# A change to a kernel

A Trainium2 kernel in Tile. Each change is traced through the code before it is run; then its result is given, and at the end why.

## The inputs

From the reference program:

~~~python
D_MODEL = 2048
BATCH = 1
SEQ = 512
DEPTH = 1
DEC_BATCH = 8
DEC_SEQ = 1
PAST_LEN = 4096
PAGE_SIZE = 128
MIX_WIDTH = D_MODEL
DN_WIDTH = MIX_WIDTH // 2
DN_HEADS = 8
DN_HEAD_DIM = DN_WIDTH // DN_HEADS
CONV_W = 4
CHUNK = 64
POOL_WIDTH = MIX_WIDTH - DN_WIDTH
POOL_WINDOWS = (2, 4, 8, 16)
N_POOL_GROUPS = len(POOL_WINDOWS)
POOL_GROUP = POOL_WIDTH // N_POOL_GROUPS
POOL_BUF = max(POOL_WINDOWS) - 1
D_FF = -(-8 * D_MODEL // (3 * 256)) * 256
IN_COLS = 4 * DN_WIDTH + 2 * DN_HEADS + POOL_WIDTH
EPS = 1e-6
kernel_name = "hymba_gdn_pool_decoder_step"
_drawn_inputs = setup_inputs
def setup_inputs(seed: int = 0) -> dict:
    key = jax.random.key(seed)
    ks = jax.random.split(key, 20)
    f32 = jnp.float32
    def nrm(k, shape, scale):
        return jax.random.normal(k, shape, f32) * scale
    x_prompt = nrm(ks[0], (BATCH, SEQ, D_MODEL), 1.0)
    x_sample = nrm(ks[1], (DEC_BATCH, DEC_SEQ, D_MODEL), 1.0)
    state_delta = nrm(ks[2], (DEPTH, DEC_BATCH, DN_HEADS, DN_HEAD_DIM, DN_HEAD_DIM), DN_HEAD_DIM ** -0.5)
    state_conv = nrm(ks[3], (DEPTH, DEC_BATCH, CONV_W - 1, 3 * DN_WIDTH), 1.0)
    state_pool = nrm(ks[4], (DEPTH, DEC_BATCH, POOL_BUF, POOL_WIDTH), 1.0)
    norm_mix = 1.0 + nrm(ks[5], (DEPTH, D_MODEL), 0.02)
    w_in = nrm(ks[6], (DEPTH, D_MODEL, IN_COLS), D_MODEL ** -0.5)
    conv_w = nrm(ks[7], (DEPTH, CONV_W, 3 * DN_WIDTH), CONV_W ** -0.5)
    a_log = jnp.log(jax.random.uniform(ks[8], (DEPTH, DN_HEADS), f32, 1.0, 16.0))
    dt = jnp.exp(jax.random.uniform(ks[9], (DEPTH, DN_HEADS), f32, math.log(1e-3), math.log(1e-1)))
    dt_bias = dt + jnp.log(-jnp.expm1(-dt))
    dn_norm = 1.0 + nrm(ks[10], (DEPTH, DN_HEAD_DIM), 0.02)
    w_pool = nrm(ks[11], (DEPTH, N_POOL_GROUPS, POOL_GROUP, POOL_GROUP), POOL_GROUP ** -0.5)
    pool_scale = 1.0 + nrm(ks[12], (DEPTH, POOL_WIDTH), 0.1)
    w_out = nrm(ks[13], (DEPTH, MIX_WIDTH, D_MODEL), (2 * DEPTH * MIX_WIDTH) ** -0.5)
    norm_ffn = 1.0 + nrm(ks[14], (DEPTH, D_MODEL), 0.02)
    w_gate_up = nrm(ks[15], (DEPTH, D_MODEL, 2 * D_FF), D_MODEL ** -0.5)
    w_down = nrm(ks[16], (DEPTH, D_FF, D_MODEL), (2 * DEPTH * D_FF) ** -0.5)
    norm_final = 1.0 + nrm(ks[17], (D_MODEL,), 0.02)
    return {"x_prompt": x_prompt, "x_sample": x_sample,
            "state_delta": state_delta, "state_conv": state_conv, "state_pool": state_pool,
            "norm_mix": norm_mix, "w_in": w_in, "conv_w": conv_w, "a_log": a_log,
            "dt_bias": dt_bias, "dn_norm": dn_norm, "w_pool": w_pool, "pool_scale": pool_scale,
            "w_out": w_out, "norm_ffn": norm_ffn, "w_gate_up": w_gate_up, "w_down": w_down,
            "norm_final": norm_final}
def setup_inputs(seed=0):
    import zlib
    import numpy as np
    out = dict(_drawn_inputs(seed))
    spreads = {}
    factors = {'dn_norm': 8.0, 'norm_ffn': 5.457, 'norm_final': 2.816}
    for name, (base, spread) in spreads.items():
        noise = np.random.default_rng([zlib.crc32(name.encode()), seed]).standard_normal(out[name].shape)
        drawn = base * np.exp(spread * noise) if base else spread * noise
        out[name] = __import__('jax').numpy.asarray(drawn.astype(out[name].dtype))
    for name, factor in factors.items():
        out[name] = (out[name] * factor).astype(out[name].dtype)
    return out
~~~

## The kernel

This version passes the check below. Parts that the changes do not touch are left out, as marked.

~~~python
from contextlib import ExitStack
import concourse.bass as bass
import concourse.tile as tile
from concourse import mybir
from concourse._compat import with_exitstack
from concourse.masks import make_identity
F32 = mybir.dt.float32
F32R = mybir.dt.float32r
I32 = mybir.dt.int32
AF = mybir.ActivationFunctionType
ALU = mybir.AluOpType
AX = mybir.AxisListType
PSUM = bass.MemoryType.PSUM
DRAM = bass.MemoryType.DRAM
P = 128
D = 2048
KT = D // P
NB = 8
SEQ = 512
NTOK = NB + SEQ
H = 8
# ... lines 22 to 26 left out
CHUNKS = ((0, 264), (264, 520))
HALF = NTOK // 2
FP = FT // 2
SIZES = (7, 7, 8)
HG = 8
BUFS = {
# ... lines 33 to 35 left out
SKEW = 3
AHEAD = 2000
class Weave:
    def __init__(self):
        self.tracks, self.wait, self.now = ([], []), [0, 0], 0
    def add(self, task, track=0, delay=0):
        self.tracks[track].append((task, self.now + delay))
    def step(self):
        self.now += 1
        for i, tasks in enumerate(self.tracks):
            self.wait[i] -= 1
            while tasks and self.wait[i] <= 0 and self.now >= tasks[0][1]:
                n = next(tasks[0][0], None)
                if n is None:
                    tasks.pop(0)
                else:
                    self.wait[i] = n
# ... lines 53 to 56 left out
def decoder_kernel(ctx, tc, x_prompt, x_sample, state_delta, state_conv, state_pool, norm_mix, w_in,
# ... lines 58 to 61 left out
    te, act, dve, pool, sp = nc.tensor, nc.scalar, nc.vector, nc.gpsimd, nc.sync
    const = ctx.enter_context(tc.tile_pool(name="const", bufs=1))
    dram = ctx.enter_context(tc.tile_pool(name="dram", bufs=1, space=DRAM))
    ps_mm = ctx.enter_context(tc.tile_pool(name="ps_mm", bufs=3, space=PSUM))
    ps_dn = ctx.enter_context(tc.tile_pool(name="ps_dn", bufs=5, space=PSUM))
    wpl = ctx.enter_context(tc.tile_pool(name="wpl", bufs=3))
    xs_ = ExitStack()
    xpl = xs_.enter_context(tc.tile_pool(name="xpl", bufs=1))
    mpl = ctx.enter_context(tc.tile_pool(name="mpl", bufs=1, side="right"))
    c1s = ExitStack()
    c1 = c1s.enter_context(tc.tile_pool(name="c1", bufs=1, side="right"))
    def pst():
        return ps_dn.tile([P, 512], F32, tag="dn", name="dn")
    ident = const.tile([P, P], F32, name="ident")
# ... lines 76 to 101 left out
    xh = xpl.tile([P, KT, NTOK], F32R, name="xh")
    xl = xpl.tile([P, KT, NTOK], F32R, name="xl")
    mixa = mpl.tile([P, 8, NTOK], F32, name="mixa")
    mixb = mpl.tile([P, 8, NTOK], F32, name="mixb")
    mix = [mixa[:, k, :] for k in range(8)] + [mixb[:, k, :] for k in range(8)]
    xhk = [xh[:, k, :] for k in range(KT)]
    xlk = [xl[:, k, :] for k in range(KT)]
    xs_d = dram.tile([KT, P, NTOK], F32, name="xs_d")
    h_d = dram.tile([KT, P, NTOK], F32, name="h_d")
    a_d = dram.tile([FP, P, 8, HALF], F32, name="a_d")
    weave = Weave()
    def granule(view, k0, n, mcols, parts=None):
        raw = wpl.tile([P, HG * P], F32, tag="raw", name="raw")
        hi = wpl.tile([P, HG * P], F32R, tag="hi", name="hi")
        lo = wpl.tile([P, HG * P], F32R, tag="lo", name="lo")
        f = n * mcols
        def load():
            sp.dma_start(raw[:, :f].rearrange("p (k c) -> p k c", k=n), view[:, k0:k0 + n, :])
        def cut(eng):
            if eng is act:
                act.copy(hi[:, :f], raw[:, :f])
            else:
                dve.tensor_tensor(lo[:, :f], raw[:, :f], hi[:, :f].bitcast(F32), op=ALU.subtract)
        if parts is None:
            with tc.high_priority(offset=AHEAD):
                load()
                cut(act)
                cut(dve)
        else:
            parts.append((load, cut))
        return (hi[:, :f].rearrange("p (k c) -> p k c", k=n),
                lo[:, :f].rearrange("p (k c) -> p k c", k=n))
    def weights(view, K, parts=None):
        ng = -(-K // HG)
        sizes = [K // ng + (1 if i < K % ng else 0) for i in range(ng)]
        out = []
        k0 = 0
        for n in sizes:
            hi, lo = granule(view, k0, n, P, parts)
            for j in range(n):
                out.append((hi[:, j, :], lo[:, j, :]))
            k0 += n
        return out
    def accumulators():
        return [ps_mm.tile([P, c1 - c0], F32, tag="mm", name="mm") for c0, c1 in CHUNKS]
    def step(acc, w, hi, lo, ci, k):
        c0, c1 = CHUNKS[ci]
        wh, wl = w[k]
# ... lines 150 to 165 stand in the diff
                step(acc, w, hi, lo, 1, i - skew)
                if i < K + skew - 1:
                    weave.step()
        finish(1)
        weave.step()
    def split(hi, lo, src):
        act.copy(hi, src)
        dve.tensor_tensor(lo, src, hi.bitcast(F32), op=ALU.subtract)
    def part(hk, half, k0=0, k1=8):
        return (mixa, mixb)[hk][:, k0:k1, HALF * half:HALF * half + HALF]
    def subtract(dst, a, b, eng=dve):
        n = dst.shape[1]
        for r in (slice(0, n // 2), slice(n // 2, n)):
            eng.tensor_tensor(dst[:, r, :], a[:, r, :], b[:, r, :], op=ALU.subtract)
    def mixed(k0, k1):
        b11, t1, b21, b22 = (part(hk, half, k0, k1) for hk in range(2) for half in range(2))
        subtract(b22, b22, t1)
        subtract(b21, b21, b22)
        subtract(t1, b22, b11, pool)
    def pow_mhalf(out, src):
        n = src.shape[0]
        pool.tensor_tensor(out, src, mhalf[:n, :src.shape[1]], op=ALU.pow)
# ... lines 188 to 194 left out
    def win_view(c0):
        return w_in[0].rearrange("(k p) c -> p k c", p=P)[:, :, c0:c0 + P]
    prm = const.tile([P, 160], F32, name="prm")
    wba_raw = c1.tile([P, KT, 16], F32, name="wba_raw")
    wba = c1.tile([P, KT, 32], F32R, name="wba")
    adt = c1.tile([P, 2 * H], F32, name="adt")
    def cw(i, t):
        return prm[:, i * 24 + t:i * 24 + t + 1]
    def nmix(k):
        return prm[:, 96 + k:97 + k]
    def nffn(k):
        return prm[:, 112 + k:113 + k]
    def nfin(k):
        return prm[:, 128 + k:129 + k]
# ... lines 209 to 214 stand in the diff
        ss0 = ph0.tile([P, 10], F32, name="ss0", bufs=1)
        rs0 = ph0.tile([P, 8], F32, name="rs0", bufs=1)
        rb = ph0.tile([P, NTOK], F32, name="rb", bufs=1)
        sel = ph0.tile([P, NB], F32, name="sel", bufs=1)
        xts = [ph0.tile([P, D if ti else P], F32, name=f"xt{ti}", bufs=1) for ti in range(5)]
        def span(ti):
# ... lines 221 to 227 stand in the diff
                dve.scalar_tensor_tensor(sq, src, 1.0, src, op0=ALU.mult, op1=ALU.mult, accum_out=out)
        def roots(ti, parts=1):
            s, r = ss0[:, 2 * ti:2 * ti + 1], rs0[:, ti:ti + 1]
            if parts == 2:
                dve.tensor_tensor(s, s, ss0[:, 2 * ti + 1:2 * ti + 2], op=ALU.add)
            dve.tensor_scalar(s, s, 1.0 / D, EPS, op0=ALU.mult, op1=ALU.add)
            pow_mhalf(r, s)
        def spread(ti):
            dg = ph0.tile([P, P], F32, name="dg")
            dve.tensor_scalar(dg, ident, rs0[:, ti:ti + 1], None, op0=ALU.mult)
# ... lines 238 to 284 stand in the diff
        sp.dma_start(adt[:, 0:H], a_log[0:1, :].broadcast_to([P, H]))
        sp.dma_start(adt[:, H:2 * H], dt_bias[0:1, :].broadcast_to([P, H]))
        pool.affine_select(out=sel, in_=ones[:, 0:NB], compare_op=ALU.is_ge, fill=0.0, base=0,
# ... lines 288 to 435 stand in the diff
    HB = H * NB
    u_d = dram.tile([HB, P], F32, name="u_d")
    kns = const.tile([P, H, NB], F32, name="kns")
    sgb = const.tile([P, 2, H, NB], F32, name="sgb")
    with ExitStack() as p1:
        p1.enter_context(tc.manual_schedule(engines={mybir.EngineType.PE}))
# ... lines 442 to 448 stand in the diff
            def take(n):
                for x in tiles:
                    if x[1] + n <= x[0].shape[1]:
                        x[1] += n
                        return x[0][:, x[1] - n:x[1]]
                raise ValueError(n)
            return take
        gcs = gt.tile([P, NCH, H], F32, name="gcs")
        negc = gt.tile([P, NCH, H], F32, name="negc")
        edec = gt.tile([P, NCH, H], F32, name="edec")
        egl = gt.tile([P, NCH, H], F32, name="egl")
        btok = gt.tile([P, 5, H], F32, name="btok")
        gcr_d = dram.tile([H, SEQ], F32, name="gcr_d")
        def gates():
            take = scratch("aq", "g3")
            bas = d1tile("s0", [32, NTOK], "bas")
            for c0, c1 in CHUNKS:
                pa = pst()[:32, :c1 - c0]
                for k in range(KT):
                    te.matmul(pa, wba[:, k, :], xh[:, k, c0:c1], start=(k == 0), stop=False)
                    te.matmul(pa, wba[:, k, :], xl[:, k, c0:c1], start=False, stop=(k == KT - 1))
                    if k % 4 == 3:
                        yield 1
                dve.tensor_copy(bas[:, c0:c1], pa)
            yield 2
            pt = pst()
            for c in range(NCH):
                te.transpose(pt[:, 32 * c:32 * c + 32], bas[:, NB + P * c:NB + P * (c + 1)], ident[:32, :32])
            pt2 = pst()
            te.transpose(pt2[:NB, 0:32], bas[:, 0:NB], ident[:32, :32])
            bt2 = take(160).rearrange("p (c j) -> p c j", c=5)
            dve.memset(bt2[:, 4, :], 0.0)
            dve.tensor_copy(bt2[:, 0:4, :], pt[:, 0:128].rearrange("p (c j) -> p c j", c=4))
# ... lines 482 to 484 left out
            al, db = adt[:, 0:H], adt[:, H:2 * H]
            eb = take(5 * H).rearrange("p (c h) -> p c h", c=5)
# ... lines 487 to 490 left out
            ax = take(5 * H).rearrange("p (c h) -> p c h", c=5)
# ... lines 492 to 511 left out
            dve.scalar_tensor_tensor(gtok, ax, -1.0, al.rearrange("p (o h) -> p o h", o=1).broadcast_to([P, 5, H]),
# ... lines 513 to 526 left out
            for c in range(NCH):
                te.matmul(pr[:H, P * c:P * (c + 1)], gtok[:, c, :], triu, start=True, stop=True)
            gr = d1tile("vs", [H, SEQ], "gr")
            dve.tensor_copy(gr, pr[:H, :])
            sp.dma_start(gcr_d, gr)
            es = take(2 * H)[:NB].rearrange("p (a h) -> p a h", a=2)
            act.activation(es[:, 0, :], gtok[:NB, 4, :], AF.Exp)
            dve.tensor_copy(es[:, 1, :], btok[:NB, 4, :])
            ds_ = take(2 * H * NB)[:NB].rearrange("p (a b) -> p a b", b=NB)
            dve.tensor_tensor(ds_, es.rearrange("p a (h o) -> p (a h) o", o=1).broadcast_to([NB, 2 * H, NB]),
                              ident[:NB, :NB].rearrange("p (o b) -> p o b", o=1).broadcast_to([NB, 2 * H, NB]),
                              op=ALU.mult)
            yield 4
            pe_ = pst()
            te.matmul(pe_[:, 0:128], ones[:NB, :], ds_.rearrange("p a b -> p (a b)"), start=True, stop=True)
# ... lines 542 to 548 stand in the diff
        kqs = gt.tile([P, H, NB, 2], F32, name="kqs")
        vsm = gt.tile([P, H, NB], F32, name="vsm")
        rcnt = gt.tile([P, 4, 16], F32, name="rcnt")
        def load_rows(rows, tags):
            out = []
            r0 = 0
            for tag in tags:
                n = min(rows.shape[0] - r0, SEQ)
                if n < P:
                    nt = d1tile(tag, [P, P], "nt")
                    sp.dma_start(nt[:n, :], rows[r0:r0 + n, :])
                    out.append((r0, [nt[:n, :]]))
                else:
                    n = n // P * P
                    nt = d1tile(tag, [P, NCH, P], "nt")
                    sp.dma_start(nt[:, :n // P, :], rows[r0:r0 + n, :].rearrange("(j p) c -> p j c", p=P))
# ... lines 565 to 567 left out
        def turned(dst, pieces):
            for r0, tiles in pieces:
                pt = pst()
                n = 0
                for t in tiles:
                    m = t.shape[0]
                    te.transpose(pt[:, n:n + m], t, ident[:m, :m])
                    n += m
                dve.tensor_copy(dst[:, r0:r0 + n], pt[:, :n])
                yield 1
        def states():
# ... lines 579 to 585 left out
            for i in range(3):
                wv = prm[:, i * 24:(i + 1) * 24].rearrange("p (t o) -> p t o", o=1).broadcast_to([P, 24, NB])
# ... lines 588 to 608 left out
                dve.tensor_scalar(rcnt[:, gi, :], itf, float(2 << gi), None, op0=ALU.mult)
            sp.dma_start(nc_sample[0, :, 0:2, :], state_conv[0, :, 1:3, :])
            sp.dma_start(np_sample[0, :, 0:14, :], state_pool[0, :, 1:15, :])
        utfs = []
        for i in range(2):
            ut = gt.tile([P, 2, NCH, P], F32, name=f"utf{i}")
            pool.memset(ut, 0.0)
            utfs.append(ut)
        sck = gt.tile([P, H, 3, NCH], F32, name="sck")
        nd_d = dram.tile([H, 4, NCH, 32, 32], F32, name="nd_d")
        ud_d = dram.tile([H, 4, 2, NCH, 32, 32], F32, name="ud_d")
        def v3(a):
            return a.rearrange("p (c j) -> p c j", c=NCH)
        def bc3(a):
# ... lines 623 to 643 stand in the diff
                dve.scalar_tensor_tensor(y, ext[:, i:i + SEQ], cw(i, t), y, op0=ALU.mult, op1=ALU.add)
            act.activation(out, y, AF.Silu)
            pool.tensor_copy(ccp[:, :, t], ext[:, SEQ:SEQ + 3])
        def decay(h):
            gcb = d1tile("g3", [P, SEQ], "gcb")
            sp.dma_start(gcb, gcr_d[h:h + 1, :].broadcast_to([P, SEQ]))
            dm = d1tile("g3", [P, SEQ], "dm")
            for c in range(NCH):
                dve.scalar_tensor_tensor(dm[:, ck(c)], gcb[:, ck(c)], gcs[:, c, h:h + 1], mneg,
                                         op0=ALU.subtract, op1=ALU.min)
            act.activation(dm, dm, AF.Exp)
            return gcb, dm
        def squares(src, ss):
            junk = d1tile("junk", [P, P], "junk")
            for c in range(NCH):
                act.activation(junk, src[:, ck(c)], AF.Square, accum_out=ss[:, c:c + 1])
        def keys(h):
            kT, nn = mixb[:, h % 4, 0:SEQ], mixb[:, 4 + h % 4, 0:SEQ]
            kd = kds[h] = d1tile("kd", [P, SEQ], "kd")
# ... lines 663 to 667 left out
            for c in range(NCH):
                te.transpose(ktp[:, ck(c)], kT[:, ck(c)], ident)
# ... lines 670 to 807 left out
        def sample_norms():
# ... lines 809 to 817 left out
            kk, qq = kqs[:, :, :, 0], kqs[:, :, :, 1]
            sq = take(192).rearrange("p (a h b) -> p a h b", a=3, h=H)
# ... lines 820 to 877 left out
        def conv_out():
            for half in range(2):
                pt = pst()
# ... lines 881 to 887 left out
            pt = pst()
# ... lines 889 to 892 left out
        def z_tile(h):
            w = weights(win_view(3072 + h * P), KT)
            def evict(ci, c0, c1, acc):
                act.activation(mix[h][:, c0:c1], acc, AF.Silu)
            product(w, xhk, xlk, evict)
        wpv = w_pool[0].rearrange("g (k p) c -> p g k c", p=P)
        def pool_tile(t, operands):
# ... lines 900 to 904 left out
            def evict(ci, c0, c1, acc):
                if ci == 0:
                    act.copy(pe0[:, 15:15 + 256], acc[:, NB:264])
                    act.copy(pcs[:, :, t], acc[:, 0:NB])
                else:
                    act.copy(pe0[:, 15 + 256:15 + 512], acc)
# ... lines 911 to 914 left out
            while d < win:
                lo = 15 - (win - 2 * d)
# ... lines 917 to 922 left out
            dve.scalar_tensor_tensor(pw[:, NB:NTOK], cur[:, 15:527], 1.0 / win, pe0[:, 15:527],
                                     op0=ALU.mult, op1=ALU.subtract)
            dve.tensor_tensor(pw[:, 0:NB], spv[:, :, t], pcs[:, :, t], op=ALU.add)
            dve.scalar_tensor_tensor(pw[:, 0:NB], pw[:, 0:NB], 1.0 / win, pcs[:, :, t],
                                     op0=ALU.mult, op1=ALU.subtract)
            hi, lo = operands(t)
            split(hi, lo, pw)
        def pool_mix(gi, dh, dl):
            hi, lo = granule(wpv[:, gi], 0, 2, 256)
            yield 1
            for mo in range(2):
                w = [(hi[:, k, mo * P:(mo + 1) * P], lo[:, k, mo * P:(mo + 1) * P]) for k in range(2)]
                m = 8 + 2 * gi + mo
                for ci, (c0, c1) in enumerate(CHUNKS):
                    acc = {ci: pst()[:, :c1 - c0]}
                    for k in range(2):
                        step(acc, w, dh, dl, ci, k)
                    with tc.high_priority(offset=AHEAD):
                        act.activation(mix[m][:, c0:c1], acc[ci], AF.Copy, scale=pscale(m - 8))
                    yield 1
        def pool_out():
            pt = pst()
            te.transpose(pt[:64, 0:P], pcs.rearrange("p b t -> p (b t)"), ident)
            st = d1tile("st", [P, P], "st")
            dve.tensor_copy(st[:64, :], pt[:64, 0:P])
# ... lines 948 to 950 left out
            pt = pst()
            te.transpose(pt[:120, 0:P], pcp.rearrange("p j t -> p (j t)"), ident)
            st = d1tile("st", [P, P], "st")
            dve.tensor_copy(st[:120, :], pt[:120, 0:P])
            sp.dma_start(np_prompt[0, 0].rearrange("j (t p) -> (j t) p", p=P), st[:120, :])
        def qv_tiles(h):
            utf = utfs[h % 2].rearrange("p a c j -> p (a c) j")
            for q in range(4):
                r = slice(32 * q, 32 * q + 32)
                sp.dma_start(utf[r, :, r], ud_d[h, q].rearrange("a c s j -> s (a c) j"))
            qT = d1tile("s0", [P, SEQ], "qT")
            qkv_tile(0, h, qT)
            vT = d1tile("s2", [P, SEQ], "vT")
            qkv_tile(2, h, vT)
            weave.add(delta(h, qT, vT), 0, 1)
        kds = {}
# ... lines 967 to 973 stand in the diff
                weave.add(keys(h), 1, 16)
            weave.add(eliminate(b), 1)
            for h in range(4 * b, 4 * b + 4):
                z_tile(h)
            for h in range(4 * b, 4 * b + 4):
                qv_tiles(h)
        weave.add(conv_out())
        weave.add(sample_norms())
        for h in range(H):
            weave.add(sample_product(h))
        weave.add(sample_out())
        splits = {}
        def operands(t):
            gi = t // 2
            if gi not in splits:
                tags = ("ext", "ext") if gi == 3 else (("aq", "vs"), ("qts", "xt_"))[gi % 2]
# ... lines 990 to 999 left out
        subtract(part(0, 1), part(0, 1), part(0, 0))
        for k in order[:14]:
            split(xhk[k], xlk[k], mix[k])
        w = weights(w_out[0].rearrange("(k p) c -> p k c", p=P)[:, :, 8 * P:9 * P], KT)
        acc_out = [ps_mm.tile([P, HALF], F32, tag="mm", name="mm") for _ in range(3)]
        def step_out(i, half):
            k = order[i]
            (wh, wl), c = w[k], slice(HALF * half, HALF * half + HALF)
            acc = acc_out[2 if half else k // 8]
            start, stop = i == 0 or not half and i == 8, i == KT - 1 or not half and i == 7
            te.matmul(acc, wh, xhk[k][:, c], start=start, stop=False)
            te.matmul(acc, wh, xlk[k][:, c], start=False, stop=False)
            te.matmul(acc, wl, xhk[k][:, c], start=False, stop=stop)
        for i in range(KT + SKEW):
            if i == 14:
                weave.finish(1)
                for k in order[14:]:
                    split(xhk[k], xlk[k], mix[k])
            if i < KT:
                step_out(i, 0)
            if i >= SKEW:
                step_out(i - SKEW, 1)
# ... lines 1022 to 1027 stand in the diff
        return stack, stack.enter_context(tc.tile_pool(name=name, bufs=bufs, side=side, reuse_waits="tile"))
    f12s, f12 = stacked("f12", side="right")
    def form_tiles(pool_, name):
        return tuple(pool_.tile([P, 8, HALF], F32R, name=name + x) for x in "hl")
    b11, b21 = form_tiles(f12, "b11"), form_tiles(f12, "b21")
    p2as, p2a = stacked("p2a", side="right")
    sqa = p2a.tile([P, NTOK], F32, name="sqa")
    rb2 = p2a.tile([P, NTOK], F32, name="rb2")
    sc0s, sc0 = stacked("sc0", side="right")
    t4s, t4p = stacked("t4p", side="right")
    p2s, p2 = stacked("p2", side="right")
    cm = p2.tile([P, 3, HALF], F32, name="cmo")
    wov = w_out[0].rearrange("(k p) c -> p k c", p=P)
    forms = {"B11": (xh[:, 0:8, 0:HALF], xl[:, 0:8, 0:HALF]), "B21": (xh[:, 8:16, 0:HALF], xl[:, 8:16, 0:HALF]),
             "B22": (xh[:, 8:16, HALF:], xl[:, 8:16, HALF:]), "T1": (xh[:, 0:8, HALF:], xl[:, 0:8, HALF:]),
# ... lines 1043 to 1048 left out
    fb = mixb.rearrange("p k c -> p (k c)")
    quarters = mixa[:, 0:4, :].rearrange("p k c -> p (k c)").rearrange("p (q c) -> p q c", q=8)
    rows = [mix[m] for m in (4, 5, 10, 11, 12, 13, 14, 15)]
    def load_raw(src, t=None):
        if t is None:
            t = wpl.tile([P, HG * P], F32, tag="raw", name="raw")
        t = t[:, :src.shape[1] * P]
        sp.dma_start(t.rearrange("p (k c) -> p k c", c=P), src)
        return t
    def cut_raw(raw, pool_=wpl):
        n = raw.shape[1]
        hi = pool_.tile([P, HG * P], F32R, tag="hi", name="hi")[:, :n]
        lo = pool_.tile([P, HG * P], F32R, tag="lo", name="lo")[:, :n]
        act.copy(hi, raw)
        dve.tensor_tensor(lo, raw, hi.bitcast(F32), op=ALU.subtract)
        return [x.rearrange("p (k c) -> p k c", c=P) for x in (hi, lo)]
    def passes(acc, w, form, start=True, stop=True, ks=None):
        (wh, wl), (xf, xg) = w, forms[form]
        for k in ks or range(wh.shape[1]):
            te.matmul(acc, wh[:, k, :], xf[:, k, :], start=start and k == 0, stop=False)
            te.matmul(acc, wh[:, k, :], xg[:, k, :], start=False, stop=False)
            te.matmul(acc, wl[:, k, :], xf[:, k, :], start=False, stop=stop and k == wh.shape[1] - 1)
    class Pair:
        def __init__(self, view, out):
            self.view, self.out, self.raw, self.w, self.bank, self.between = view, out, {}, {}, {}, {}
        def load(self, name, t=None):
            self.raw[name] = load_raw(self.view(int(name[1]) - 1, int(name[2]) - 1), t)
        def cut(self, name, pool_=wpl):
# ... lines 1077 to 1193 left out
    def roots(half):
        pn = pst()
        for j, t0 in enumerate((0, P, HALF - P)):
            te.matmul(pn[:, 2 * j:2 * j + 2], sqa[:, HALF * half + t0:HALF * half + t0 + P], ones[:, 0:2],
                      start=True, stop=True)
        sv = p2a.tile([P, 3], F32, tag="sv", name="sv")
        rv = p2a.tile([P, 3], F32, tag="rv", name="rv")
        dve.tensor_scalar(sv, pn[:, 0:6].rearrange("p (j o) -> p j o", o=2)[:, :, 0], 1.0 / D, EPS,
                          op0=ALU.mult, op1=ALU.add)
        pow_mhalf(rv, sv)
        return rv
# ... lines 1205 to 1209 left out
    def spread(half, dg):
        pb = pst()[:, :HALF]
        te.matmul(pb, ones, dg, start=True, stop=True)
        act.copy(rb2[:, HALF * half:HALF * half + HALF], pb)
# ... lines 1214 to 1217 left out
    def normed(hk, half, k0, k1, eng=dve):
        x, rb = part(hk, half, k0, k1), rb2[:, HALF * half:HALF * half + HALF]
        eng.tensor_tensor(x, x, rb.rearrange("p (o c) -> p o c", o=1).broadcast_to([P, k1 - k0, HALF]), op=ALU.mult)
    def mix_t1(k0, k1, eng=dve):
        x = part(0, 0, k0, k1)
        eng.tensor_tensor(x, part(0, 1, k0, k1), x, op=ALU.subtract)
    def cut_form(name, src, k0=0, k1=8):
        hi, lo = forms[name]
# ... lines 1226 to 1239 left out
    def squares_out(now=False):
        while ready and (now or ready[0][1] + 1 < clock[0]):
            m, _ = ready.pop(0)
            sq = p2.tile([P, NTOK], F32, tag="sq", name="sq")
# ... lines 1244 to 1261 left out
    for k0 in (0, 6):
# ... lines 1263 to 1281 left out
    for half, c in enumerate(halves):
# ... lines 1283 to 1324 left out
        dve.tensor_tensor(x, x, acc, op=ALU.add)
    def finish(i, half, acc):
        c = slice(HALF * half, HALF * half + HALF)
        add_to(i, half, acc)
        sq = p2.tile([P, NTOK], F32, tag="sq", name="sq")[:, c]
# ... lines 1330 to 1332 left out
    for half in range(2):
# ... lines 1334 to 1420 left out
    def second(step):
        if step == 0:
            gu[2].load("A22")
            cut_form("T4", part(1, 0))
            gu[2].load("A21", fb[:, 0:1024])
        elif step == 1:
            gu[2].load("A12")
        elif step == 2:
            gu[2].cut("A11")
            gu[2].add("S3")
        elif step == 3:
            gu[2].cut("A22")
        else:
            gu[2].cut("S3")
            gu[2].add("S2")
# ... lines 1436 to 1439 left out
    def fetch(name, part_):
        n = SIZES[part_]
        staged[name] = []
        for r in range(0, n, 2):
            k = min(2, n - r)
            if part_ == 0:
                st = rows[len(spare) % len(rows)]
                spare.append(name)
            else:
                st = stage[-1][1].tile([P, NTOK], F32, tag="st", name="st", bufs=7)
            st = st.rearrange("p (k c) -> p k c", k=2)[:, 0:k, :]
            fp = sum(SIZES[:part_]) + r
            pool.dma_start(st, a_d[fp:fp + k, :, QUARTER.index(name), :].rearrange("k p c -> p k c"))
            staged[name].append((r, st))
    def fill(name, part_):
        if name not in staged:
            fetch(name, part_)
        hi, lo = forms[name]
# ... lines 1458 to 1462 left out
    def squares(now=False):
        if ready and (now or ready[0][3] < clock[0]):
            m, c0, c1, _ = ready.pop(0)
            x = mix[m][:, c0:c1]
            first = m == 2 * ORDER[0]
            sq = sq2 if first else wdp.tile([P, NTOK], F32, tag="sq", name="sq")
# ... lines 1469 to 1472 left out
    def add_up(eng=pool):
        while adding:
            sq, total = adding.pop(0)
            eng.tensor_tensor(total, total, sq, op=ALU.add)
    def down_pair(part_, mp):
        q0, q1 = sum(SIZES[:part_]), sum(SIZES[:part_ + 1])
        def out(i, half, a, b):
            m, c0 = 2 * mp + i, HALF * half
# ... lines 1481 to 1489 left out
    ORDER = (3, 2, 5, 6, 7, 4, 0, 1)
# ... lines 1491 to 1495 left out
    def turn(events, p, r21, part_=0):
        for x in events:
            if x[0] == "+":
                p.load(x[1:], r21 if x == "+A21" else None)
            elif x[0] in "A-":
                p.cut(x.strip("-"))
            elif x[0] == "S":
                p.add(x)
            elif x[0] == "<":
                fetch(x[1:], part_)
            else:
                fill(x, part_)
# ... lines 1508 to 1519 left out
    def cross(part_, last, done=None, then=None):
# ... lines 1521 to 1547 left out
    def tokens(t, r, kgs=range(4)):
# ... lines 1549 to 1551 left out
        for kg in kgs:
            pt = pst()[:NT]
# ... lines 1554 to 1629 left out
    for i, (shape, dtype) in enumerate(_OUTS):
# ... lines 1631 to 1636 left out
~~~

## The check

Each version is built for the chip and then run in the instruction-level simulator with its race detector on. The run must end, and the outputs must be finite and agree with the reference within bounds. A version can fail by a data race, a semaphore race, a deadlock, NaN or inf, wrong values, a read of memory that it has not written, or a refusal by the build. The simulator fills memory that was never written with NaN and refuses most reads of bytes that still belong to an earlier tile. Tile gives a tile its slot at its first write; tiles of one tag take their slots in the order in which the code first writes them, while other ready work may be reordered; a deadlock over slots is found when the kernel is built.

## Change 1, to the kernel above

~~~diff
--- before.py
+++ after.py
@@ -150,16 +150,15 @@
         te.matmul(acc[ci], wh, hi[k][:, c0:c1], start=(k == 0), stop=False)
         te.matmul(acc[ci], wh, lo[k][:, c0:c1], start=False, stop=False)
         te.matmul(acc[ci], wl, hi[k][:, c0:c1], start=False, stop=(k == len(w) - 1))
-    def product(w, hi, lo, evict, acc=None, done=0, skew=SKEW):
+    def product(w, hi, lo, evict, skew=SKEW):
         K = len(w)
-        acc = acc or accumulators()
+        acc = accumulators()
         def finish(ci):
             with tc.high_priority(offset=AHEAD):
                 evict(ci, *CHUNKS[ci], acc[ci])
         for i in range(K + skew):
             if i < K:
-                if i >= done:
-                    step(acc, w, hi, lo, 0, i)
+                step(acc, w, hi, lo, 0, i)
                 if i == K - 1:
                     finish(0)
             if i >= skew:
@@ -209,6 +208,19 @@
     def pscale(k):
         return prm[:, 144 + k:145 + k]
     dnw = prm[:, 152:153]
+    pres = ExitStack()
+    pre = pres.enter_context(tc.tile_pool(name="pre", bufs=1))
+    ccs = pre.tile([P, NB, 24], F32, name="ccs")
+    def columns():
+        ext = pre.tile([P, 3 + SEQ], F32, tag="ext", name="ext", bufs=2)
+        pool.memset(ext[:, 0:3], 0.0)
+        return ext
+    def to_columns(ext, t, ci, acc):
+        if ci == 0:
+            act.copy(ext[:, 3:3 + 256], acc[:, NB:264])
+            act.copy(ccs[:, :, t], acc[:, 0:NB])
+        else:
+            act.copy(ext[:, 3 + 256:3 + 512], acc)
     with tc.tile_pool(name="ph0", bufs=2) as ph0, tc.high_priority(offset=10 * AHEAD), tc.manual_schedule():
         pr1 = ph0.tile([P, P], F32, name="pr1", bufs=1)
         pr2 = ph0.tile([32, P], F32, name="pr2", bufs=1)
@@ -221,7 +233,7 @@
             return slice(NB + P * (ti - 1), NB + P * ti) if ti else slice(0, NB)
         def square_sums(ti, eng, cols=slice(0, D), j=0):
             src, out = xts[ti][:, cols], ss0[:, 2 * ti + j:2 * ti + j + 1]
-            sq = ph0.tile([P, D], mybir.dt.bfloat16, name=f"sq{j}", bufs=1)[:, :src.shape[1]]
+            sq = ph0.tile([P, D // 2 if j else D], mybir.dt.bfloat16, name=f"sq{j}", bufs=1)[:, :src.shape[1]]
             if eng is act:
                 act.activation(sq, src, AF.Square, accum_out=out)
             else:
@@ -238,47 +250,57 @@
             pb = pst()
             te.matmul(pb[:, :P], ones, dg, start=True, stop=True)
             return pb
-        def rows(ti, pb):
+        def on_all(ti, pb):
             dve.tensor_copy(rb[:, span(ti)], pb[:, :P])
         class Block:
-            def __init__(self, ti, kg):
-                self.ti, self.kg = ti, kg
-                self.half = (mixa, mixb)[kg // 2]
-                self.raw = self.half[:, 4 * (kg % 2):4 * (kg % 2) + 4, span(ti)]
-                self.hi = xh[:, 4 * kg:4 * kg + 4, span(ti)]
-                self.lo = xl[:, 4 * kg:4 * kg + 4, span(ti)]
+            def __init__(self, ci, j):
+                self.ci, self.k = ci, 2 * j
+                self.cols = slice(NB + 256 * ci, NB + 256 * ci + 256)
+                self.raw = (mixa, mixb)[j // 4][:, self.k % 8:self.k % 8 + 2, self.cols]
+                self.hi = xh[:, self.k:self.k + 2, self.cols]
+                self.lo = xl[:, self.k:self.k + 2, self.cols]
             def turn(self):
                 self.pt = pt = pst()
-                for kk in range(4):
-                    k = 4 * self.kg + kk
-                    te.transpose(pt[:, kk * P:(kk + 1) * P], xts[self.ti][:, k * P:(k + 1) * P], ident)
+                for kk in range(2):
+                    for t in range(2):
+                        c = 256 * kk + P * t
+                        te.transpose(pt[:, c:c + P], xts[1 + 2 * self.ci + t][:, (self.k + kk) * P:(self.k + kk + 1) * P],
+                                     ident)
             def fetch(self):
-                act.copy(self.raw, self.pt.rearrange("p (k c) -> p k c", k=4))
-            def norm(self):
-                self.xm = ph0.tile([P, 4, P], F32, name="xm", bufs=4)
-                for kk in range(4):
-                    dve.scalar_tensor_tensor(self.xm[:, kk, :], self.raw[:, kk, :], nmix(4 * self.kg + kk),
-                                             rb[:, span(self.ti)], op0=ALU.mult, op1=ALU.mult)
+                act.copy(self.raw, self.pt.rearrange("p (k c) -> p k c", k=2))
+            def norm(self, n=None):
+                if not n:
+                    self.xm = ph0.tile([P, 2, 256], F32, name="xm", bufs=4)
+                c = slice(0, 256) if n is None else slice(P * n, P * n + P)
+                r = slice(self.cols.start + c.start, self.cols.start + c.stop)
+                for kk in range(2):
+                    dve.scalar_tensor_tensor(self.xm[:, kk, c], self.pt[:, 256 * kk + c.start:256 * kk + c.stop],
+                                             nmix(self.k + kk), rb[:, r], op0=ALU.mult, op1=ALU.mult)
             def high(self):
                 act.copy(self.hi, self.xm)
-            def low(self, eng):
-                eng.tensor_tensor(self.lo, self.xm, self.hi.bitcast(F32), op=ALU.subtract)
+            def low(self):
+                dve.tensor_tensor(self.lo, self.xm, self.hi.bitcast(F32), op=ALU.subtract)
         def load_x(ti):
             sp.dma_start(xts[ti], x_prompt[0][P * (ti - 1):P * ti, :])
+        parts = []
+        w_first = weights(win_view(1024), KT, parts)
+        w_second = weights(win_view(1024 + P), KT // 2, parts)
+        raw3 = wpl.tile([P, HG * P], F32, tag="raw", name="raw")
+        hi3, lo3 = (ph0.tile([P, HG * P], F32R, name=f"{x}3", bufs=1) for x in ("hi", "lo"))
+        w_second += [tuple(x[:, k * P:(k + 1) * P] for x in (hi3, lo3)) for k in range(HG)]
         load_x(1)
         sp.dma_start(pr1[96:112, :], norm_mix[0].rearrange("(t p) -> t p", p=P))
         sp.dma_start(pr1[112:128, :], norm_ffn[0].rearrange("(t p) -> t p", p=P))
         sp.dma_start(pr1[0:96, :], conv_w[0].rearrange("i (t p) -> (i t) p", p=P))
+        sp.dma_start(xts[0], x_sample.rearrange("b s (k p) -> (b s k) p", p=P))
         load_x(2)
-        sp.dma_start(xts[0], x_sample.rearrange("b s (k p) -> (b s k) p", p=P))
+        parts[0][0]()
         load_x(3)
+        parts[1][0]()
         load_x(4)
+        parts[2][0]()
         sp.dma_start(wba_raw, w_in[0].rearrange("(k p) c -> p k c", p=P)[:, :, 4096:4112])
-        parts = []
-        w_first = weights(win_view(1024), KT, parts)
-        w_second = weights(win_view(1024 + P), KT, parts)
-        for load, cut in parts[:3]:
-            load()
+        sp.dma_start(raw3.rearrange("p (k c) -> p k c", k=HG), win_view(1024 + P)[:, HG:2 * HG, :])
         sp.dma_start(pr2[0:16, :], norm_final.rearrange("(t p) -> t p", p=P))
         sp.dma_start(pr2[16:24, :], pool_scale[0].rearrange("(t p) -> t p", p=P))
         sp.dma_start(pr2[24:25, :], dn_norm[0:1, :])
@@ -288,148 +310,124 @@
                            pattern=[[-KT, NB]], channel_multiplier=1)
         pool.affine_select(out=sel, in_=sel, compare_op=ALU.is_ge, fill=0.0, base=KT - 1,
                            pattern=[[KT, NB]], channel_multiplier=-1)
+        acc_first, acc_second = accumulators(), [None, None]
+        ext_first, ext_second = columns(), columns()
+        B = [Block(ci, j) for ci in range(2) for j in range(8)]
+        half = slice(0, D // 2), slice(D // 2, D)
+        def first(ci, j):
+            for k in (2 * j, 2 * j + 1):
+                step(acc_first, w_first, xhk, xlk, ci, k)
+        def second(ci, j):
+            if acc_second[ci] is None:
+                acc_second[ci] = ps_mm.tile([P, CHUNKS[ci][1] - CHUNKS[ci][0]], F32, tag="mm", name="mm")
+            for k in (2 * j, 2 * j + 1):
+                step(acc_second, w_second, xhk, xlk, ci, k)
+        def spill(kg):
+            m, r = (mixa, mixb)[kg // 2], slice(4 * (kg % 2), 4 * (kg % 2) + 4)
+            pool.dma_start(xs_d[4 * kg:4 * kg + 4].rearrange("k p c -> p k c"), m[:, r, :])
+        square_sums(1, act, half[0], 0)
+        square_sums(1, dve, half[1], 1)
         ptp = pst()
         te.transpose(ptp[:, 0:128], pr1, ident)
+        pt0 = pst()
+        te.transpose(pt0[:, 0:P], xts[0], ident)
+        roots(1, 2)
+        square_sums(0, act, slice(0, P))
         dve.tensor_copy(prm[:, 0:128], ptp[:, 0:128])
-        acc_first, acc_second = accumulators(), accumulators()
-        B = [Block(ti, kg) for ti in (1, 2) for kg in range(4)]
-        B += [Block(ti, kg) for ti, kg in ((3, 0), (3, 1), (4, 0), (4, 1), (3, 2), (4, 2), (3, 3), (4, 3))]
-        def first(ci, k0, k1):
-            for k in range(k0, k1):
-                step(acc_first, w_first, xhk, xlk, ci, k)
-        def second(ci, k0, k1):
-            for k in range(k0, k1):
-                step(acc_second, w_second, xhk, xlk, ci, k)
-        def spill(kg):
-            half, r = (mixa, mixb)[kg // 2], slice(4 * (kg % 2), 4 * (kg % 2) + 4)
-            sp.dma_start(xs_d[4 * kg:4 * kg + 4].rearrange("k p c -> p k c"), half[:, r, :])
-        square_sums(1, act, slice(0, D // 2), 0)
-        square_sums(1, dve, slice(D // 2, D), 1)
-        B[0].turn()
-        B[1].turn()
-        B[0].fetch()
-        roots(1, 2)
-        B[1].fetch()
-        square_sums(0, act, slice(0, P))
-        square_sums(2, act)
-        B[2].turn()
-        pb = spread(1)
-        rows(1, pb)
-        B[3].turn()
-        B[2].fetch()
         sb = ph0.tile([P, P], F32, name="sb", bufs=1)
         dve.tensor_scalar(sb, ones, ss0[:, 0:1], None, op0=ALU.mult)
-        B[0].norm()
-        roots(2)
         pb = pst()
         te.matmul(pb[:, :NB], sb, sel, start=True, stop=True)
+        for h in range(2):
+            act.copy((mixa, mixb)[h][:, :, 0:NB],
+                     pt0[:, 0:P].rearrange("p (b k) -> p k b", k=KT)[:, 8 * h:8 * h + 8, :])
         dve.tensor_scalar(rb[:, 0:NB], pb[:, :NB], 1.0 / D, EPS, op0=ALU.mult, op1=ALU.add)
         pow_mhalf(rb[:, 0:NB], rb[:, 0:NB])
-        B[3].fetch()
-        pt0 = pst()
-        te.transpose(pt0[:, 0:P], xts[0], ident)
-        B[4].turn()
-        B[1].norm()
+        pb1 = spread(1)
+        square_sums(2, act, half[0], 0)
+        square_sums(2, dve, half[1], 1)
+        roots(2, 2)
+        on_all(1, pb1)
+        for i in range(3):
+            B[i].turn()
+        parts[0][1](act)
+        B[0].norm(0)
+        B[0].fetch()
+        pb2 = spread(2)
+        B[1].norm(0)
+        on_all(2, pb2)
+        B[0].norm(1)
         B[0].high()
-        for half in range(2):
-            act.copy((mixa, mixb)[half][:, :, 0:NB],
-                     pt0[:, 0:P].rearrange("p (b k) -> p k b", k=KT)[:, 8 * half:8 * half + 8, :])
-        B[5].turn()
-        pb = spread(2)
-        B[4].fetch()
-        B[2].norm()
-        B[1].high()
-        B[0].low(pool)
-        B[5].fetch()
-        B[6].turn()
-        B[3].norm()
-        B[1].low(pool)
-        B[2].high()
-        rows(2, pb)
-        B[6].fetch()
-        B[7].turn()
-        B[3].high()
-        B[7].fetch()
-        B[4].norm()
-        B[3].low(pool)
-        B[2].low(dve)
-        square_sums(3, act)
-        B[5].norm()
-        parts[0][1](act)
-        B[4].high()
-        B[4].low(pool)
-        B[5].high()
-        for i in range(8, 12):
-            B[i].turn()
+        parts[0][1](dve)
+        B[1].fetch()
         xms = ph0.tile([P, KT, NB], F32, name="xms", bufs=1)
-        for half in range(2):
-            r = slice(8 * half, 8 * half + 8)
-            dve.tensor_tensor(xms[:, r, :], (mixa, mixb)[half][:, :, 0:NB],
-                              prm[:, 96 + 8 * half:104 + 8 * half].rearrange("p (k o) -> p k o", o=1)
+        for h in range(2):
+            r = slice(8 * h, 8 * h + 8)
+            dve.tensor_tensor(xms[:, r, :], (mixa, mixb)[h][:, :, 0:NB],
+                              prm[:, 96 + 8 * h:104 + 8 * h].rearrange("p (k o) -> p k o", o=1)
                               .broadcast_to([P, 8, NB]), op=ALU.mult)
         dve.tensor_tensor(xms, xms, rb[:, 0:NB].rearrange("p (o b) -> p o b", o=1).broadcast_to([P, KT, NB]),
                           op=ALU.mult)
-        B[6].norm()
-        roots(3)
         act.copy(xh[:, :, 0:NB], xms)
-        parts[0][1](dve)
-        B[6].high()
-        B[5].low(pool)
+        B[0].low()
+        B[1].norm(1)
         dve.tensor_tensor(xl[:, :, 0:NB], xms, xh[:, :, 0:NB].bitcast(F32), op=ALU.subtract)
-        pb3 = spread(3)
-        B[7].norm()
-        parts[1][1](act)
-        B[7].high()
-        B[6].low(pool)
-        parts[1][1](dve)
-        B[7].low(dve)
-        rows(3, pb3)
-        B[8].fetch()
-        B[9].fetch()
-        square_sums(4, act)
-        B[10].fetch()
-        first(0, 0, 4)
-        B[8].norm()
-        B[8].high()
-        B[9].norm()
-        roots(4)
-        B[12].turn()
-        first(0, 4, 8)
-        parts[2][1](act)
-        B[11].fetch()
-        B[9].high()
-        pb4 = spread(4)
-        B[13].turn()
-        B[8].low(pool)
-        parts[2][1](dve)
-        rows(4, pb4)
-        B[9].low(pool)
-        first(0, 8, 12)
-        B[12].fetch()
-        B[13].fetch()
-        first(0, 12, 16)
-        for i in range(10, 19):
+        pbs = {}
+        for i in range(17):
+            if i + 2 < 16:
+                B[i + 2].fetch()
+            if i + 1 < 16:
+                B[i + 1].high()
+            if i == 1:
+                square_sums(3, act)
+            if i == 2:
+                parts[1][1](act)
+            if i == 3:
+                square_sums(4, act)
+            if i == 4:
+                parts[2][1](act)
+            if i == 6:
+                act.copy(hi3, raw3)
+            if i + 2 < 16:
+                B[i + 2].norm()
+            if i + 1 < 16:
+                B[i + 1].low()
+            if i == 2:
+                roots(3)
+                parts[1][1](dve)
+            if i == 3:
+                pbs[3] = spread(3)
+            if i == 4:
+                roots(4)
+                on_all(3, pbs[3])
+                parts[2][1](dve)
+            if i == 5:
+                pbs[4] = spread(4)
+                on_all(4, pbs[4])
+            if i == 6:
+                dve.tensor_tensor(lo3, raw3, hi3.bitcast(F32), op=ALU.subtract)
+            ci, j = divmod(i, 8)
             if i < 16:
-                B[i].norm()
-            if i + 4 < 16:
-                B[i + 4].turn()
-                B[i + 4].fetch()
+                first(ci, j)
+            if i + 3 < 16:
+                B[i + 3].turn()
+            if i == 7:
+                to_columns(ext_first, H, 0, acc_first[0])
+            if i in (9, 11, 13, 15):
+                spill((i - 9) // 2)
+            if 4 <= i < 12:
+                second(0, i - 4)
             if i == 11:
-                second(0, 0, 4)
-            if i == 13:
-                second(0, 4, 8)
-            if 11 <= i < 17:
-                B[i - 1].high()
-            if 12 <= i < 18:
-                B[i - 2].low((dve, pool, pool)[i % 3])
-            if i in (14, 16, 17, 18):
-                first(1, 4 * (i - 15) if i > 14 else 0, 4 * (i - 14) if i > 14 else 4)
+                to_columns(ext_second, H + 1, 0, acc_second[0])
+            if i == 15:
+                to_columns(ext_first, H, 1, acc_first[1])
+            if 11 <= i < 16:
+                second(1, i - 11)
+            if i == 16:
+                for j in range(5, 8):
+                    second(1, j)
         split(wba[:, :, 0:16], wba[:, :, 16:32], wba_raw)
-        for kg in (2, 3, 0, 1):
-            spill(kg)
-        parts[3][0]()
-        parts[3][1](act)
-        parts[3][1](dve)
+        to_columns(ext_second, H + 1, 1, acc_second[1])
         ptq = pst()
         te.transpose(ptq[:, 0:25], pr2[:25, :], ident[:25, :25])
         dve.tensor_copy(prm[:, 128:153], ptq[:, 0:25])
@@ -442,7 +440,7 @@
         gt = p1.enter_context(tc.tile_pool(name="gt", bufs=1))
         d1 = p1.enter_context(tc.tile_pool(name="d1", bufs=1))
         def d1tile(tag, shape, name, dtype=F32):
-            return d1.tile(shape, dtype, tag=tag, name=name, bufs=BUFS[tag])
+            return (pre if tag == "ext" else d1).tile(shape, dtype, tag=tag, name=name, bufs=BUFS[tag])
         def scratch(*tags):
             width = {"nb": 1024, "u": 1024}
             tiles = [[d1tile(t, [P, width.get(t, SEQ)], "sc_" + t), 0] for t in tags]
@@ -542,7 +540,6 @@
             dve.tensor_copy(sgb.rearrange("p a h b -> p (a h b)"), pe_[:, 0:128])
         scv = gt.tile([P, 24, NB], F32, name="scv")
         spv = gt.tile([P, NB, 8], F32, name="spv")
-        ccs = gt.tile([P, NB, 24], F32, name="ccs")
         ccp = gt.tile([P, 3, 24], F32, name="ccp")
         pcs = gt.tile([P, NB, 8], F32, name="pcs")
         pcp = gt.tile([P, POOLBUF, 8], F32, name="pcp")
@@ -623,21 +620,12 @@
             return a.rearrange("p (c o) -> p c o", o=1).broadcast_to([P, NCH, P])
         def ck(c):
             return slice(P * c, P * (c + 1))
-        def qkv_tile(sec, h, out, w=None, acc=None, done=0):
+        def qkv_tile(sec, h, out, ext=None):
             t = sec * 8 + h
-            ext = d1tile("ext", [P, 3 + SEQ], "ext")
-            pool.memset(ext[:, 0:3], 0.0)
-            def evict(ci, c0, c1, acc):
-                if ci == 0:
-                    act.copy(ext[:, 3:3 + 256], acc[:, NB:264])
-                    act.copy(ccs[:, :, t], acc[:, 0:NB])
-                else:
-                    act.copy(ext[:, 3 + 256:3 + 512], acc)
-            if done < KT:
-                product(w or weights(win_view(sec * 1024 + h * P), KT), xhk, xlk, evict, acc, done)
-            else:
-                for ci, (c0, c1) in enumerate(CHUNKS):
-                    evict(ci, c0, c1, acc[ci])
+            if ext is None:
+                ext = columns()
+                product(weights(win_view(sec * 1024 + h * P), KT), xhk, xlk,
+                        lambda ci, c0, c1, acc: to_columns(ext, t, ci, acc))
             y = d1tile("y", [P, SEQ], "y")
             dve.tensor_scalar(y, ext[:, 0:SEQ], cw(0, t), None, op0=ALU.mult)
             for i in range(1, 4):
@@ -967,7 +955,7 @@
         for b in range(2):
             for h in range(4 * b, 4 * b + 4):
                 qkv_tile(1, h, mixb[:, h % 4, 0:SEQ],
-                         *{0: (w_first, acc_first, KT), 1: (w_second, acc_second, 8)}.get(h, ()))
+                         {0: ext_first, 1: ext_second}.get(h))
                 if h == 0:
                     weave.add(states())
                     weave.add(gates(), 1)
@@ -1022,6 +1010,7 @@
             weave.step()
         mixed(2, 8)
         mixed(0, 2)
+    pres.close()
     c1s.close()
     def stacked(name, bufs=1, side="left"):
         stack = ExitStack()
~~~

### Trace

1. Hunks in order.
- `product` loses `acc` and `done`.
- New left pool `pre` holds `ccs` (768 B) and tag `ext` (bufs=2), with `columns` and `to_columns`.
- `sq1` shrinks to D//2.
- `Block` becomes two k-tiles by 256 tokens, and `norm` now reads PSUM.
- `w_second` is half in `wpl` and half in `hi3`/`lo3` in `ph0`; `raw3` is a fourth `raw` tile. The SP loads are reordered.
- The phase-0 program is rewritten as a 17-trip loop, with `acc_second` created lazily and spills moved to the Pool queue.
- `d1tile` routes `ext` to `pre`, and `ccs` leaves `gt`.
- `qkv_tile` takes a ready `ext` for heads 0 and 1.
- `pres.close()` is added.

2. Block geometry. B[0] has ci=0, j=0, cols 8:264. B[8] has cols 264:520. `turn` writes pt columns 256*kk+P*t, with t picking xts[1+2*ci+t]. This is 4 × 128 = 512 fp32, exactly one bank. For ci=1 the tiles are xts[3] and xts[4], whose spans are 264:392 and 392:520. `raw` for j=3 is mixa 6:8 and for j=4 mixb 0:2. These transposes do not accumulate, so sharing a bank is harmless here.

3. `norm(n)`: n=0 and n=None allocate `xm`, and n=1 reuses it. B[0] runs 0 then 1 before `high`; B[1] likewise, with `norm(1)` before trip 0's `B[1].high()`. Columns of `rb` are 8:136 (`on_all(1)`) and 136:264 (`on_all(2)`, issued before `B[0].norm(1)`). B[8] is normed at i=6 and needs spans 3 and 4: `on_all(3)` is at i=4 and `on_all(4)` at i=5. All are written in time. The operand mix is one PSUM tensor, an SBUF pointer and an SBUF tensor, and the Trainium skill's PSUM page allows at most one PSUM tensor input on VectorE.

4. Do ACT `fetch` and DVE `norm` collide in one bank? ScalarE and VectorE reading one bank × quadrant would be an error per the skill's PSUM page. Both accesses go to one Tile tile, however, and Tile serialises same-bank pairs of two engines. For B[0] the order is norm(0), fetch, norm(1), with no cycle.

5. ps_dn, 5 slots, in PE order: ptp, pt0, pb, pb1, B0, B1, B2, pb2, B3, B4. B1 needs ptp (the prm copy), B2 needs pt0 (two ACT copies), pb2 needs pb, and B3 needs pb1 (`on_all(1,pb1)`). B4 is turned at i=1 and needs B0 or pb2, whose readers are all before the loop. In a middle trip, i=5, the live set is about B7, pb4 and B8. At i=3, `spread(3)` finds B5 live and B3, B4 already read. Each release stands earlier in the code than the write that needs it. No cycle.

6. Loop dataflow. At trip i, `first` needs B[i] high and low, both issued in trip i-1 (B[0] before the loop). Trip 0: fetch B2, high B1, norm B2, low B1, first(0,0), turn B3. Trip 8: B[9] high/low, B[10] norm, first(1,0). Trip 13: B[15] fetch and norm. Trip 14: B[15] high and low. Trip 15: first(1,7). Trip 16: only second(1,5..7). `xm` has 4 slots: B[i+2] reuses B[i-2], whose `low` was in trip i-3. Closed.

7. ps_mm, 3 slots, by first write: acc_first[0] at i=0, acc_second[0] at i=4, acc_first[1] at i=8, acc_second[1] at i=11. The fourth needs acc_first[0], evacuated by `to_columns(ext_first, H, 0, ...)` at i=7. `second(0,j)` for j=0..7 spans i=4..11 and is then evacuated at i=11. `second(1,·)` covers j=0..4 at i=11..15 and 5..7 at i=16. `start` fires at k=0, `stop` at k=15, and len(w_second)=8+8=16. Every group has its own bank, so no has_written clearing crosses groups.

8. Weights. `parts` has 2 + 1 entries, and parts[2] is cut at i=4, in front of second(0,0). `hi3`/`lo3` are cut at i=6, and k=8 is first used at i=8. raw3's DMA needs parts[0]'s raw slot, freed by cuts written later in the code. Does SP block something those cuts need? Behind it on SP are pr2, a_log and dt_bias. The cuts need only parts[0]'s load, pr1, x_sample and xts[1], xts[2], all ahead of raw3. pr2 is read at the tail. No hang.

9. RMS path. roots(1,2) and roots(2,2) use ss0 columns 2,3 and 4,5; roots(3) and roots(4) use 6 and 8. `sq1` only ever takes 1024 columns, while `sq0` keeps 2048 for tiles 3 and 4. Sample columns of xh/xl are written before the loop, ahead of first(0,0).

10. Spills: kg=0 at i=9 needs B0, B1, B8, B9 fetched (the last at i=7). kg=3 at i=15 needs B14, B15 fetched (i=12, 13). All rows and the eight sample columns are complete. It is a plain DMA from the GpSimd queue, which is legal, and later writes to mixb are ordered by Tile.

11. Space in ph0, in bytes: wpl 36864, xpl 66560, mpl 33280, c1 5440, pre 768+4160=4928. With `ph0`'s own 61088 the sum is 208160 of about 212,800, leaving about 4,700 for `const`. Printed const tiles are prm 640, kns and sgb 768, ident 512; ones, mhalf and epst add 576. Some const lines are left out, so the margin is about 2 KiB and not provable.

12. `ext` lifetime. Both slots are filled in ph0. Head 2's `columns()` needs ext_first, read by head 0's y chain and `pool.tensor_copy(ccp...)`, written earlier. `conv_out` reads `ccs` before `pres.close()`. On the left side gt and d1 close with p1, then pre, with xpl beneath: the nesting holds. BUFS["ext"] is left out.

13. Weave timing. Each product makes 15 + 1 = 16 steps. Is `eliminate(0)` still traced before `qv_tiles(0)` reads `ud_d`? Before: heads 1, 2, 3 plus four z tiles, 112 steps. After: heads 2, 3 plus z, 96 steps. The key delays also move: keys(3) becomes eligible at 48 instead of 64, so 48 steps remain after it either way. Only if gates plus three `keys` take much more than 48 steps would slack shrink. Gates print 8 + 2 + 4 steps plus hidden ones, and the `keys` yields are left out. Track 1 runs in order, so gates still precede keys.

14. Weighing. No printed line breaks order, slots or values. The riskiest new access is DVE reading `self.pt` while ACT reads it too, closed by same-bank serialisation inside one tile. The residual risks are the 96-step deadline for `ud_d` and the SBUF total, both resting on left-out lines. The forecast is a pass.

Verdict before the run: it passes the check (chance of passing: 76 in 100).

### Result

The version passed the check. It also gave the right result on a Trainium2 chip.

## Why change 1 passed

A near version read memory that it had not written, or went out of bounds:

~~~text
RuntimeError: Attempt to read data for sbuf tensor rb_134 (id: 29) accessed memory that's partially uninitialized
~~~

From that version to this one:

~~~diff
--- before.py
+++ after.py
@@ -380,11 +380,11 @@
                 B[i + 1].high()
             if i == 1:
+                square_sums(3, act)
+            if i == 2:
                 parts[1][1](act)
-            if i == 2:
-                square_sums(3, act)
             if i == 3:
+                square_sums(4, act)
+            if i == 4:
                 parts[2][1](act)
-            if i == 4:
-                square_sums(4, act)
             if i == 6:
                 act.copy(hi3, raw3)
@@ -393,18 +393,18 @@
             if i + 1 < 16:
                 B[i + 1].low()
-            if i == 1:
+            if i == 2:
+                roots(3)
                 parts[1][1](dve)
             if i == 3:
-                roots(3)
-                parts[2][1](dve)
+                pbs[3] = spread(3)
             if i == 4:
-                pbs[3] = spread(3)
-            if i == 5:
                 roots(4)
                 on_all(3, pbs[3])
+                parts[2][1](dve)
+            if i == 5:
+                pbs[4] = spread(4)
+                on_all(4, pbs[4])
             if i == 6:
-                pbs[4] = spread(4)
                 dve.tensor_tensor(lo3, raw3, hi3.bitcast(F32), op=ALU.subtract)
-                on_all(4, pbs[4])
             ci, j = divmod(i, 8)
             if i < 16:
~~~

The easiest place to break is `rb`. `B[8]` is the first block with ci=1, so its `norm()` reads `rb` columns 264:520, the spans of token tiles 3 and 4. `B[i + 2].norm()` reaches it at i=6.

In this version `on_all(3, pbs[3])` stands at i=4 and `on_all(4, pbs[4])` at i=5, both before that read. Their sources are also written earlier: `square_sums(4, act)` at i=3, `roots(4)` at i=4 and `pbs[4] = spread(4)` at i=5.

The near version had `on_all(4, pbs[4])` under `if i == 6:`, below the `B[i + 2].norm()` of the same trip. Columns 264:392 were already written there and 392:520 were not. The message names `rb_134` and says "partially uninitialized". It names no instruction; `B[8].norm()` is the likely reader, since it is the first to touch columns 392:520.

The deciding rule comes from the message and the stated check: most reads of never-written bytes are refused, and this read of `rb` was. Tile orders a read behind writes already traced; a write that stands later in the code cannot supply it.

The trace in hindsight. The forecast was right. Step 3 decided it: "B[8] is normed at i=6 and needs spans 3 and 4", with `on_all(4)` at i=5, is exactly the ordering that the near version lacked. Steps 11 and 13 rested partly on left-out lines: the rest of `const`, and the yields of `keys` and `eliminate`. Step 12 left `BUFS["ext"]` open. The pass settles that the build finds space, and that the 96 weave steps before `qv_tiles(0)` suffice for these inputs. The correct result on the chip supports the shared DVE and ACT reads of `self.pt` in step 4.

To carry over. When a software-pipelined loop processes blocks ahead of its index and block sizes change, find for each slice of a shared operand the first trip that reads it, and check that the statement writing it stands earlier, including within the same trip.
